# A change to a kernel

A Trainium2 kernel in Tile. Each change is traced through the code before it is run; then its result is given, and at the end why.

## The inputs

From the reference program:

~~~python
D_MODEL = 1024
BATCH = 1
SEQ = 512
DEPTH = 1
D_MIX = D_MODEL
D_LRU = D_MIX // 2
LRU_BLOCKS = 8
LRU_BLOCK = D_LRU // LRU_BLOCKS
CONV_WIDTH = 4
LRU_C = 8.0
N_HEADS = 8
N_KV_HEADS = 2
GQA_GROUP = N_HEADS // N_KV_HEADS
HEAD_DIM = (D_MIX - D_LRU) // N_HEADS
D_ATTN = N_HEADS * HEAD_DIM
WINDOW = 128
BLOCK_Q = 128
D_FF = 2816
RMS_EPS = 1e-6
D_IN = 2 * D_LRU + (N_HEADS + 2 * N_KV_HEADS) * HEAD_DIM
MASK_VALUE = -1e30
DEPTH_2 = 2
GRID_W = 64
CTX_LEN = 256
N_MIXERS = 4
D_FF_2 = -(-8 * D_MODEL // (3 * 256)) * 256
DEEPNORM_ALPHA = (2 * DEPTH_2) ** 0.25
DEEPNORM_BETA = (8 * DEPTH_2) ** -0.25
LN_EPS = 1e-5
ROPE_BASE = 10000.0
CHUNK = 64
NEG_INF = -1e30
RET_HEADS = 4
RET_DK = D_MODEL // RET_HEADS
RET_DV = 2 * RET_DK
NA_HEADS = 16
NA_DH = D_MODEL // NA_HEADS
NA_WIN_ROWS = 8
NA_WIN_COLS = 16
NA_QBLOCK_W = 16
NA_BAND_W = NA_QBLOCK_W + NA_WIN_COLS
MLA_HEADS = 16
MLA_NOPE = 64
MLA_ROPE = 32
MLA_V = 64
MLA_Q_LORA = 512
MLA_KV_LORA = 256
MLA_QBLOCK = 128
def setup_inputs(seed=0):
    out = dict(first_inputs(seed))
    for name, value in second_inputs(seed + 1).items():
        if name != "x":
            out[name + "_2"] = value
    return out
def setup_inputs(seed=0):
    import zlib
    import numpy as np
    out = dict(_drawn_inputs(seed))
    spreads = {}
    factors = {'b_rg': 23.322,
     'b_ig': 8.0,
     'ffn2_post_g': 3.373,
     'ada_b_2': 5.858,
     'ln_g_2': 2.856,
     'ln_b_2': 2.764,
     'na_rpb_2': 64.0}
    for name, (base, spread) in spreads.items():
        noise = np.random.default_rng([zlib.crc32(name.encode()), seed]).standard_normal(out[name].shape)
        drawn = base * np.exp(spread * noise) if base else spread * noise
        out[name] = __import__('jax').numpy.asarray(drawn.astype(out[name].dtype))
    for name, factor in factors.items():
        out[name] = (out[name] * factor).astype(out[name].dtype)
    return out
~~~

## The kernel

This version passes the check below. Parts that the changes do not touch are left out, as marked.

~~~python
import numpy as np
from contextlib import ExitStack
import concourse.bass as bass
import concourse.tile as tile
from concourse import mybir
from concourse.masks import make_identity
F = mybir.dt.float32
R = mybir.dt.float32r
AF = mybir.ActivationFunctionType
OP = mybir.AluOpType
AX = mybir.AxisListType
PSUM = bass.MemoryType.PSUM
P = 128
KT = 8
T = 512
TC = 256
NF = 22
RMS_EPS = 1e-6
LN_EPS = 1e-5
ALPHA = 4 ** 0.25
# ... lines 21 to 26 stand in the diff
STOP = None
def f32(ap):
    return ap.bitcast(F)
def parts(nk):
    n = -(-nk // 4)
    per = -(-nk // n)
    return [(i, min(i + per, nk)) for i in range(0, nk, per)]
class Weights:
# ... lines 35 to 40 left out
    def load(self, upto):
        while self.nd < min(upto, len(self.specs)):
            ap = self.specs[self.nd][1]
            n = ap.shape[1]
            t = self.pool.tile([P, 512], F, tag="wr", name=f"wr{self.nd}", bufs=self.nraw)
# ... lines 46 to 48 left out
    def split(self, upto):
        while self.ns < min(upto, len(self.specs)):
            tag, ap, held = self.specs[self.ns]
            if not held and self.live == self.nparts:
                break
            n = ap.shape[1]
            self.load(self.ns + self.nraw)
            t = self.raw.pop(self.ns)
            if held:
                h, l = self.slot(self.ns)
            else:
                h = self.pool.tile([P, 512], R, tag="wh", name=f"wh{self.ns}", bufs=self.nparts)
                l = self.pool.tile([P, 512], R, tag="wl", name=f"wl{self.ns}", bufs=self.nparts)
                self.live += 1
            self.nc.scalar.copy(h[:, :n], t[:, :n])
            e = self.nc.gpsimd if self.ns % 2 and self.ns > 8 else self.nc.vector
            e.tensor_tensor(out=l[:, :n], in0=t[:, :n], in1=f32(h[:, :n]), op=OP.subtract)
            self.parts[self.ns] = (h, l)
            self.ns += 1
    def pump(self):
        self.split(self.i + self.ahead)
        self.load(self.ns + self.nraw)
    def many(self, tag, n):
        i = self.i
        assert all(self.specs[i + j][0] == tag for j in range(n)), (self.specs[i][0], tag)
        self.split(i + n)
        self.i += n
        self.pump()
        if self.hook is not None:
            self.hook()
        return [self.parts.pop(i + j) for j in range(n)]
    def done(self, n):
        self.live -= n
def body(tc, d, out, vcol):
# ... lines 83 to 85 left out
    def spool(name, **kw):
        g = tc.tile_pool(name=name, bufs=1, reuse_waits="tile", **kw)
        p = g.__enter__()
        open_pools.append(g)
        return p
    def close():
        open_pools.pop().__exit__(None, None, None)
    specs = []
    def slabs(tag, ap, held=False):
        for i in range(ap.shape[0]):
            specs.append((tag, ap[i], held))
# ... lines 97 to 107 stand in the diff
    for m in range(4, 10):
        slabs("win", d["w_in"][m])
    slabs("bd", d["bd"])
    for m in range(10, 14):
        slabs("win", d["w_in"][m])
    slabs("wo", d["w_o"][:, 0])
    slabs("wo", d["w_o"][:, 1], True)
    ffn_specs("f2", CH_A)
    for h in range(4):
        for m in range(4):
            slabs("rqk", d["ret_qk"][h, m])
        if h:
            slabs("ro", d["ret_o"][h - 1])
        slabs("rv", d["ret_v"][h])
        for m in range(4):
            slabs("rg", d["ret_g"][h, m])
    slabs("ro", d["ret_o"][3], True)
    ffn_specs("g0", CH_B)
    for p in range(2):
        for m in range(2):
            slabs("nqk", d["na_qk"][p, m])
    slabs("nv", d["na_v"][0])
    for p in range(8):
        if 1 <= p < 7:
            for m in range(2):
                slabs("nqk", d["na_qk"][p + 1, m])
        if p % 2 and p < 7:
            slabs("nv", d["na_v"][(p + 1) // 2])
        if p % 2 == 0 and p > 0:
            slabs("no", d["na_o"][p // 2 - 1])
    slabs("no", d["na_o"][3])
    ffn_specs("g1", CH_A)
    base = spool("base")
    psm = spool("psm", space=PSUM)
    W = Weights(tc, base, specs, 4, 9, 4)
    def pmm():
        return psm.tile([P, 512], F, tag="mm", name="mm", bufs=4)
    def psmall():
        return psm.tile([P, 512], F, tag="sm", name="sm", bufs=2)
    def pax():
        return psm.tile([P, 512], F, tag="ax", name="ax", bufs=2)
    def t2(w=512):
        return base.tile([P, 512], F, tag="t2", name="t2", bufs=5)[:, :w]
    def tiny(n=8, tag="tiny", bufs=8):
        return base.tile([P, 16], F, tag=tag, name=tag, bufs=bufs)[:, :n]
    vec = base.tile([P, d["vec"].shape[1]], F, name="vec")
    ident = base.tile([P, P], F, name="ident")
    ones = base.tile([P, P], F, name="ones")
    mean_w = base.tile([P, P], F, name="mean_w")
# ... lines 157 to 162 left out
    aH = [base.tile([P, T], R, name=f"aH{k}") for k in range(KT)]
    aL = [base.tile([P, T], R, name=f"aL{k}") for k in range(KT)]
    acc = base.tile([P, T], F, name="acc")
    acc2 = base.tile([P, T], F, name="acc2")
    accc = base.tile([P, TC], F, name="accc")
    rpre = base.tile([P, T], F, name="rpre")
    def yc(k, shape=(P, T), dt=F):
        return base.tile(list(shape), dt, tag=f"yc{k}", name=f"yc{k}")
    def mm3(ps, wh, wl, xh, xl, start, stop):
        pe.matmul(ps, wh, xh, start=start, stop=False)
        pe.matmul(ps, wh, xl, start=False, stop=False)
        pe.matmul(ps, wl, xh, start=False, stop=stop)
    def job(ps, ws, xh, xl, cs, per=4, done=0):
        nk = len(xh)
        for k in range(nk):
            wh, wl = ws[k // per]
            ks = slice((k % per) * P, (k % per + 1) * P)
            mm3(ps, wh[:, ks], wl[:, ks], xh[k][:, cs], xl[k][:, cs], k == 0, k == nk - 1)
        W.done(done)
    def skewed(n, *stages):
        for s in range(n + len(stages) - 1):
# ... lines 184 to 186 left out
            yield
    def split(h, l, src):
        act.copy(h, src)
        dve.tensor_tensor(out=l, in0=src, in1=f32(h), op=OP.subtract)
    def mul(o, a, b):
        dve.tensor_tensor(out=o, in0=a, in1=b, op=OP.mult)
    def add(o, a, b, e=None):
        (e or dve).tensor_tensor(out=o, in0=a, in1=b, op=OP.add)
    def sub(o, a, b):
        dve.tensor_tensor(out=o, in0=a, in1=b, op=OP.subtract)
    def stt(o, a, s, b, op0, op1, e=None):
        (e or dve).scalar_tensor_tensor(out=o, in0=a, scalar=s, in1=b, op0=op0, op1=op1)
    def stat(a, w, n, eps, factor, res):
        nt = w // P
# ... lines 201 to 207 stand in the diff
        pool.tensor_tensor(out=r[:, :nt], in0=s[:, :nt], in1=mhalf[:, :nt], op=OP.pow)
        dg = base.tile([P, 512], F, tag="dg", name="dg", bufs=1)
        for j in range(nt):
            dve.tensor_scalar(out=dg[:, j * P : (j + 1) * P], in0=ident[:], scalar1=r[:, j : j + 1], scalar2=factor, op0=OP.mult, op1=OP.mult)
        yield
        pb = psmall()
        pe.matmul(pb[:, :w], ones[:], dg[:, :w], start=True, stop=True)
        res.append(pb[:, :w])
    def adv(ch, n=1):
        for _ in range(n):
            next(ch, None)
# ... lines 219 to 242 stand in the diff
            add(x[m][:, cs], x[m][:, cs], t)
        yield from skewed(KT, update, *after)
# ... lines 245 to 277 stand in the diff
        yield from skewed(KT, scaled, low)
# ... lines 279 to 302 stand in the diff
            for j in range(n - ctx_n, n):
                if len(cts) % 2 == 0:
                    pc = pax()
# ... lines 306 to 314 stand in the diff
        fs = spool("ffn")
        def h_slot(_=None):
            return tuple(fs.tile([P, T], R, tag=n, name=n, bufs=nh) for n in ("hH", "hL"))
# ... lines 318 to 327 stand in the diff
                for i in range(2):
                    if pend:
                        gu.append(pend.pop(0))
                        if ctx is not None:
                            guc.append(pendc.pop(0))
# ... lines 333 to 369 stand in the diff
            H, L = [a for a, _ in hs], [a for _, a in hs]
            Hc, Lc = [a for a, _ in hc], [a for _, a in hc]
            last = c == len(chunks) - 1
            wss = []
# ... lines 374 to 399 stand in the diff
        def evac(m, cs, ps, c):
            if c == 0:
                act.copy(y[m][:, cs], ps)
# ... lines 403 to 409 stand in the diff
        def new(w=8):
            n[0] += 1
            return base.tile([P, w], F, name=f"c{n[0]}")
        return new
    newv = vec_ops()
    def ada_work(todo):
        ap = spool("ada")
        cl = ap.tile([P, 1024], F, name="cl")
# ... lines 418 to 420 left out
        act.activation(out=cl[:], in_=cl[:], func=AF.Silu)
        act.activation(out=cc[:], in_=cc[:], func=AF.Silu)
# ... lines 423 to 428 left out
        def gen():
            load(0)
            yield
            for n, (l, i) in enumerate(todo):
                load(n + 1)
                t = tiles.pop(n)
                for c, m in ((cl, mlat), (cc, mctx)):
                    if m is mctx and l == 1 and i >= 16:
                        continue
                    junk = ap.tile([P, 1024], F, tag="junk", name="junk", bufs=1)
                    dve.scalar_tensor_tensor(out=junk[:], in0=t[:], scalar=1.0, in1=c[:], op0=OP.mult, op1=OP.mult, accum_out=m[:, l, i : i + 1])
                    yield
# ... lines 441 to 464 left out
        for cs in HALVES:
# ... lines 466 to 469 left out
    W.hook = hook_of(ada, 2)
    ch = ffn(start_chain(), CH_A, True, post_evac(y, len(CH_A) - 1), lambda cs: rms_chain(cs, y, "ffn1_post_g", 0.5, pre(cs, "mix_pre_g"), rpre_tail))
    W.hook = None
# ... lines 473 to 482 left out
    mx = spool("mix")
# ... lines 484 to 526 left out
        ps = pmm()
        job(ps[:], W.many("win", 2), aH, aL, ALL, done=2)
        return ps
    ps = win()
# ... lines 531 to 533 left out
    ps = win()
# ... lines 535 to 537 left out
    for j in range(4):
        ps = win()
# ... lines 540 to 545 left out
        if j == 0:
# ... lines 547 to 550 left out
            for i in range(2):
                h = slice(64 * i, 64 * i + 64)
                split(vH[i][:, :, h], vL[i][:, :, h], pt[:, :, h])
    bd = W.many("bd", 2)
    for c in range(4):
        h = mx.tile([P, T], R, tag="ptH", name="xcH", bufs=4)
        l = mx.tile([P, T], R, tag="ptL", name="xcL", bufs=4)
        split(h[:], l[:], xc[c])
        for i, (dst, b) in enumerate(((rg, "b_rg"), (ig, "b_ig"))):
            ps = pmm()
            ks = slice(c * P, (c + 1) * P)
            mm3(ps[:], bd[i][0][:, ks], bd[i][1][:, ks], h[:], l[:], True, True)
            act.activation(out=dst[c], in_=ps[:], func=AF.Sigmoid, bias=v(b, c))
    W.done(2)
    for c in range(4):
        th, a2 = t2(), t2()
        act.activation(out=th, in_=rg[c], func=AF.Tanh, scale=s8[:, c : c + 1])
        act.activation(out=a2, in_=rg[c], func=AF.Exp, scale=s16[:, c : c + 1])
        mul(ig[c], ig[c], xc[c])
        stt(xc[c], a2, 1.0, th, OP.add, OP.mult)
        act.activation(out=rg[c], in_=rg[c], func=AF.Exp, scale=s8[:, c : c + 1])
    for c in range(4):
        act.activation(out=xc[c], in_=xc[c], func=AF.Sqrt, scale=-1.0)
        mul(ig[c], ig[c], xc[c])
        dve.tensor_tensor_scan(out=xc[c], data0=rg[c], data1=ig[c], initial=0.0, op0=OP.mult, op1=OP.add)
    yl = xc
    for c in range(4):
        ps = win()
        t = t2()
        mul(t, ps[:], rpre[:])
# ... lines 581 to 592 stand in the diff
            qs, ks = slice(n * P, (n + 1) * P), slice(n * P, n * P + 256)
            for j in range(2):
                for a, b, st, sp in ((qH, kH, True, False), (qH, kL, False, False), (qL, kH, False, True)):
                    for i in range(2):
                        h = slice(64 * i, 64 * i + 64)
                        pe.matmul(pp[i][:, j], a[2 * jp + j][h, qs], b[h, ks], start=st, stop=sp)
            mk = mask[:, 0:1, :].broadcast_to([P, 2, 256])
            for i in range(2):
                stt(S[:, 4 * i + 2 * jp : 4 * i + 2 * jp + 2], pp[i], 0.125, mk, OP.mult, OP.add)
# ... lines 602 to 607 left out
        dve.tensor_scalar(out=mxx, in0=mxx, scalar1=-1.0, scalar2=None, op0=OP.mult)
        for i in range(8):
            act.activation(out=S[:, i], in_=S[:, i], func=AF.Exp, bias=mxx[:, i : i + 1], accum_out=den[:, i : i + 1])
        act.activation(out=es, in_=es, func=AF.Exp)
        add(den, den, es)
        dve.reciprocal(out=ri, in_=den)
        for i in range(8):
            dve.tensor_scalar(out=S[:, i], in0=S[:, i], scalar1=ri[:, i : i + 1], scalar2=None, op0=OP.mult)
# ... lines 616 to 618 left out
        for kt in kts:
            for i in range(2):
                pt = pax()
                for j in range(4):
                    pe.transpose(pt[:, j * P : (j + 1) * P], S[:, 4 * i + j, kt * P : (kt + 1) * P], ident[:])
                h = mx.tile([P, T], R, tag="ptH", name="ptH", bufs=4)
                l = mx.tile([P, T], R, tag="ptL", name="ptL", bufs=4)
                split(h[:], l[:], pt[:])
                b = n - 1 + kt
                pts.append((vH[i][:, b], vL[i][:, b], h, l))
                if len(pts) > 1:
                    vh, vl, h, l = pts[-2]
                    mm3(po[:], vh, vl, h[:], l[:], len(pts) == 2, False)
        vh, vl, h, l = pts[-1]
        mm3(po[:], vh, vl, h[:], l[:], False, True)
        act.copy(yat[:, :, n * P : (n + 1) * P], po.rearrange("p (j q) -> p j q", j=4))
# ... lines 635 to 645 stand in the diff
    slots = [(t[:, 2 * i], t[:, 2 * i + 1]) for t in big for i in range(2)]
    slots += [tuple(mx.tile([P, T], R, tag=n, name=n, bufs=4) for n in ("ptH", "ptL")) for _ in range(4)]
    W.slot = lambda _: slots.pop(0)
    for m in range(8):
        ps = pmm()
        job(ps[:], W.many("wo", 1), aH[:4], aL[:4], ALL, done=1)
# ... lines 652 to 658 stand in the diff
            act.copy(r_at[:], res[1])
        mul(y[m][:], ps[:], r_lru[:])
    chain1 = None
    mix_chain = lambda cs: rms_chain(cs, y, "mix_post_g", 1.0, pre(cs, "ffn2_pre_g"), rpre_tail)
    wss = []
    for cs in HALVES:
        for m in range(8):
            if len(wss) < 8:
                wss += W.many("wo", 1)
            else:
                W.pump()
            ps = pmm()
            job(ps[:, :256], wss[m : m + 1], aH[4:], aL[4:], cs)
# ... lines 672 to 678 stand in the diff
            chain1 = mix_chain(cs)
        else:
            finish(chain1)
    close()
    ch = mix_chain(HALVES[1])
    if STOP == "mix":
        finish(ch)
        return dump(x)
    ada = ada_work(todo[40:])
    W.hook = hook_of(ada, 2)
    def mod(tile_, l, i):
        return lambda m: tile_[:, l, 8 * i + m : 8 * i + m + 1]
    add(mlat[:, 0, 0:40], mlat[:, 0, 0:40], v("ada_b", 0, 40))
    add(mctx[:, 0, 0:40], mctx[:, 0, 0:40], v("ada_b", 0, 40))
    for t in (mlat, mctx):
        dve.tensor_scalar(out=t[:, 0, 8:16], in0=t[:, 0, 8:16], scalar1=1.0, scalar2=None, op0=OP.add)
        dve.tensor_scalar(out=t[:, 0, 32:40], in0=t[:, 0, 32:40], scalar1=1.0, scalar2=None, op0=OP.add)
    def modulate_in(cs):
        tt = {}
        def high(m):
            a = tt[m] = t2(cs.stop - cs.start)
            dve.tensor_scalar(out=a, in0=x[m][:, cs], scalar1=mod(mlat, 0, 1)(m), scalar2=mod(mlat, 0, 0)(m), op0=OP.mult, op1=OP.add)
            act.copy(aH[m][:, cs], a)
            act.activation(out=x[m][:, cs], in_=x[m][:, cs], func=AF.Copy, scale=ALPHA)
        def low(m):
            sub(aL[m][:, cs], tt.pop(m), f32(aH[m][:, cs]))
# ... lines 705 to 707 left out
    ch = ffn(ch, CH_A, True, post_evac(y, len(CH_A) - 1), lambda cs: rms_chain(cs, y, "ffn2_post_g", 0.5, modulate_in(cs), no_tail))
    W.hook = None
    finish(ada)
# ... lines 711 to 715 left out
    xcx = [l0.tile([P, TC], F, name=f"xc{k}") for k in range(KT)]
# ... lines 717 to 720 left out
    add(mlat[:, 1], mlat[:, 1], v("ada_b", 48, 48))
    add(mctx[:, 1, 0:16], mctx[:, 1, 0:16], v("ada_b", 48, 16))
    for t, r in ((mlat, (8, 32)), (mctx, (8,))):
        for c in r:
            dve.tensor_scalar(out=t[:, 1, c : c + 8], in0=t[:, 1, c : c + 8], scalar1=1.0, scalar2=None, op0=OP.add)
    def joined(mt, l, i, lm, scale_i, shift_i):
# ... lines 727 to 729 left out
        mul(a[:], g, s1)
        mul(c[:], b, s1)
        add(c[:], c[:], sh)
        return (lambda m: a[:, m : m + 1]), (lambda m: c[:, m : m + 1])
    def resid(l, i):
        a, c = newv(), newv()
        dve.tensor_scalar(out=a[:], in0=v("ln_g", 16 * l + 8 * i, 8), scalar1=ALPHA, scalar2=None, op0=OP.mult)
        dve.tensor_scalar(out=c[:], in0=v("ln_b", 16 * l + 8 * i, 8), scalar1=ALPHA, scalar2=None, op0=OP.mult)
# ... lines 738 to 743 left out
    cH, cL = [], []
    def ctx_in():
        for k in range(KT):
            t = yc(k, (P, 2, TC), R)
            cH.append(t[:, 0])
            cL.append(t[:, 1])
        for k in range(KT):
            a = t2(TC)
            dve.tensor_scalar(out=a, in0=xcx[k][:], scalar1=mod(mctx, 0, 1)(k), scalar2=mod(mctx, 0, 0)(k), op0=OP.mult, op1=OP.add)
            split(cH[k], cL[k], a)
# ... lines 754 to 776 stand in the diff
    nlg = rp.tile([P, 8], F, name="nlg")
    cb = rp.tile([P, 8], F, name="cb")
    nc.scalar.dma_start(out=nlg[:], in_=d["decay"].broadcast_to([P, 8]))
    act.activation(out=nlg[:], in_=nlg[:], func=AF.Exp)
    dve.tensor_scalar(out=lg[:], in0=nlg[:], scalar1=-1.0, scalar2=None, op0=OP.mult)
    evac_mix = res_evac(mod(mlat, 0, 2), mod(mctx, 0, 2), 1)
    def ret_out(h, yH, yL, ycH, ycL):
        for m in range(8):
            ws = W.many("ro", 1)
            ps = pmm()
            job(ps[:], ws, yH, yL, ALL)
            evac_mix(m, ALL, ps[:], 0)
            ct = pax()[:, :TC]
            job(ct, ws, ycH, ycL, CS, done=1)
            evac_mix(m, None, ct, 0)
    prev = None
    for h in range(4):
        if h:
            pss, cts = [], []
            for m in range(4):
                ws = W.many("rqk", 2)
                ps = pmm()
                job(ps[:], ws, aH, aL, ALL)
                pss.append(ps)
                if m % 2 == 0:
                    pc = pax()
                ct = pc[:, (m % 2) * TC : (m % 2 + 1) * TC]
                job(ct, ws, cH, cL, CS, done=2)
                cts.append(ct)
        rope = rp.tile([P, 2, T], F, tag="C", name="rope")
        nc.sync.dma_start(out=rope[:], in_=d["rope"])
        qk = []
        for n in range(2):
            p1, p2 = pss[2 * n : 2 * n + 2]
            if n == 0:
                oh = [rp.tile([P, T], R, tag=f"q{i}H", name="qH") for i in range(2)]
                ol = [rp.tile([P, T], R, tag=f"q{i}L", name="qL") for i in range(2)]
                oc = [rp.tile([P, 2, TC], R, tag=f"qc{i}", name="qc") for i in range(2)]
                hl = [(oh[i][:], ol[i][:]) for i in range(2)]
                hc = [(oc[i][:, 0], oc[i][:, 1]) for i in range(2)]
            else:
                oh = [rp.tile([P, T + TC], R, tag=f"k{i}H", name="kH") for i in range(2)]
                ol = [rp.tile([P, T + TC], R, tag=f"k{i}L", name="kL") for i in range(2)]
                hl = [(oh[i][:, :T], ol[i][:, :T]) for i in range(2)]
# ... lines 821 to 847 left out
        g2 = rp.tile([P, 2, T], F, tag="C", name="g2").rearrange("p a b -> p (a b)")[:, :896]
# ... lines 849 to 854 left out
        C = rp.tile([P, 2, T], F, tag="C", name="C")
# ... lines 856 to 866 left out
        for s, ps in enumerate(pvs):
            hh = rp.tile([P, 512], R, tag=f"v{s}H", name="vH")
            ll = rp.tile([P, 512], R, tag=f"v{s}L", name="vL")
            split(hh[:], ll[:], ps[:])
            vv.append((hh, ll))
        (ql, qc, _, _), (_, _, kh, kl) = qk
        def scores(s, qs, w):
            ps = pax()
            for i in range(2):
                mm3(ps[:, :w], kh[i][:, s * P : (s + 1) * P], kl[i][:, s * P : (s + 1) * P], *qs[i], i == 0, i == 1)
            return ps[:, :w]
        def weigh(ps, D):
            w = ps.shape[-1]
            t = t2(w)
            stt(t, ps, 1.0 / 16, D, OP.mult, OP.mult)
            hh = rp.tile([P, T], R, tag="attH", name="attH", bufs=2)[:, :w]
            ll = rp.tile([P, T], R, tag="attL", name="attL", bufs=2)[:, :w]
            split(hh, ll, t)
            return hh, ll
        pys = [pmm() for _ in range(4)]
        ps = scores(0, ql, T)
        for s in range(6):
            D = G[:, 384 - 128 * s : 896 - 128 * s] if s < 4 else C[:, s - 4]
            hh, ll = weigh(ps, D)
            if s < 5:
                ps = scores(s + 1, ql, T)
            for j in range(4):
                js = slice(j * P, (j + 1) * P)
                mm3(pys[j][:], vv[s][0][:, js], vv[s][1][:, js], hh, ll, s == 0, s == 5)
        pcx = [scores(4 + i, qc, TC) for i in range(2)]
        ac = [weigh(pcx[i], G[:, 384 - 128 * i : 640 - 128 * i]) for i in range(2)]
# ... lines 898 to 904 stand in the diff
            for i in range(2):
                mm3(pyc[j // 2][:, (j % 2) * TC : (j % 2 + 1) * TC], vv[4 + i][0][:, js], vv[4 + i][1][:, js], *ac[i], i == 0, i == 1)
        yrc = [rp.tile([P, 2, TC], F, tag=f"qc{i}", name="yrc") for i in range(2)]
# ... lines 908 to 917 stand in the diff
            ws = W.many("rg", 2)
            ps = pmm()
            job(ps[:], ws, aH, aL, ALL)
            ct = pax()[:, :TC]
            job(ct, ws, cH, cL, CS, done=2)
            if j == 0:
                adv(st, 2)
                finish(st)
                act.copy(rl[:, 0], res[0])
                adv(stc, 2)
                finish(stc)
                act.copy(rl[:, 1, CS], res[1])
            hh = rp.tile([P, T], R, tag=f"v{j}H", name="yH")
            ll = rp.tile([P, T], R, tag=f"v{j}L", name="yL")
            s = t2()
            act.activation(out=s, in_=ps[:], func=AF.Silu)
            pool.tensor_tensor(out=yr[j][:], in0=yr[j][:], in1=rl[:, 0], op=OP.mult)
            mul(s, s, yr[j][:])
            split(hh[:], ll[:], s)
            yH.append(hh)
            yL.append(ll)
            if j % 2 == 0:
                tt = [rp.tile([P, 2, TC], R, tag=f"v{4 + j // 2}{'HL'[i]}", name="ycx") for i in range(2)]
            hh, ll = tt[0][:, j % 2], tt[1][:, j % 2]
            s = t2(TC)
            act.activation(out=s, in_=ct, func=AF.Silu)
            mul(s, s, rl[:, 1, CS])
            mul(s, s, yrc[j // 2][:, j % 2])
            split(hh, ll, s)
            ycH.append(hh)
            ycL.append(ll)
        prev = (yH, yL, ycH, ycL)
        if h == 2:
            def slot(n):
                i = n - first_o
                if i < 2:
                    return tuple(rp.tile([P, T + TC], R, tag=f"k{i}{c}", name="wo") for c in "HL")
# ... lines 955 to 959 left out
                    t = rp.tile([P, 2, T], R, tag="C", name="wo")
                    return t[:, 0], t[:, 1]
                return tuple(rp.tile([P, 2, TC], R, tag=f"qc{i}", name="wo").rearrange("p a b -> p (a b)") for i in range(2))
            first_o = [n for n, x_ in enumerate(specs) if x_[0] == "ro"][-8]
            W.slot = slot
    yH, yL, ycH, ycL = prev
    chain1 = None
    wss = []
    for cs in HALVES:
        for m in range(8):
            if len(wss) < 8:
                wss += W.many("ro", 1)
            else:
                W.pump()
# ... lines 974 to 985 stand in the diff
            finish(chain1)
    close()
    ch = ln_lat(HALVES[1], j_l00, r_00)
    chc = ln_ctx(j_c00, r_00)
    if STOP == "mixl0":
        finish(ch)
        finish(chc)
        return dump(x)
    evac_f0 = res_evac(mod(mlat, 0, 5), mod(mctx, 0, 5), len(CH_B) - 1)
    ch = ffn(ch, CH_B, False, evac_f0, lambda cs: ln_lat(cs, j_l01, r_01), 4, (cH, cL), chc)
    chc = ln_ctx(j_c01, (None, None))
    if STOP == "l0":
        finish(ch)
        finish(chc)
        return dump(x)
    pss, cts = first_jobs("nqk", 4, ch, (cH, cL), 4, chc)
# ... lines 1002 to 1007 left out
    qs, ks, kcs, vbs, vcs, os_ = {}, {}, {}, {}, {}, {}
    def q_evac(p, ps):
        t = t2()
        act.activation(out=t.rearrange("p (c r q) -> p c r q", c=4, r=8), in_=ps.rearrange("p (r c q) -> p c r q", r=8, c=4), func=AF.Copy, scale=0.125)
        hh = na.tile([P, T], R, tag="qH", name="qH", bufs=2)
        ll = na.tile([P, T], R, tag="qL", name="qL", bufs=2)
        split(hh[:], ll[:], t)
        qs[p] = hh, ll
    def k_evac(p, ps, ct):
        hh = na.tile([P, T], R, tag="kH", name="kH", bufs=2)
        ll = na.tile([P, T], R, tag="kL", name="kL", bufs=2)
        split(hh[:], ll[:], ps)
        ks[p] = hh, ll
# ... lines 1021 to 1023 left out
    def qk_jobs(p):
        for m in range(2):
            ws = W.many("nqk", 2)
# ... lines 1027 to 1032 left out
            else:
                ct = pax()[:, :TC]
# ... lines 1035 to 1037 left out
    def v_jobs(g):
        ws = W.many("nv", 4)
        scr = dr.tile([T, 256], F, tag="scr", name="scr", bufs=2)
        vc = [na.tile([P, 2, 2, 192], R, tag="vc", name="vc", bufs=3) for _ in range(2)]
        for s in range(6):
# ... lines 1043 to 1045 left out
            for k in range(KT):
                wh, wl = ws[k // 2]
# ... lines 1048 to 1057 left out
            else:
                for i in range(2):
                    pool.memset(f32(vc[i][:, :, s - 4, 64:128]), 0.0)
                    src = ps[:, i * P : (i + 1) * P].rearrange("p (h f) -> p h f", h=2)
# ... lines 1062 to 1075 left out
    def out_jobs(g):
        oh, ol = [os_[2 * g + i][0] for i in range(2)], [os_[2 * g + i][1] for i in range(2)]
# ... lines 1078 to 1085 left out
    def attend(p):
# ... lines 1087 to 1090 left out
        for i in range(2):
            hd = 2 * p + i
            hs = slice(64 * i, 64 * i + 64)
# ... lines 1094 to 1130 left out
            def ctx_part(kt, first, last):
                pt = transposed(2 + kt)
                hh = na.tile([P, T], R, tag="pH", name="pH", bufs=2)
# ... lines 1134 to 1149 left out
        hh = na.tile([P, T], R, tag="oH", name="oH", bufs=2)
# ... lines 1151 to 1160 left out
    for p in range(8):
# ... lines 1162 to 1171 left out
        if p == 0:
            finish(v_jobs(0))
        for _ in at:
            adv(bg)
        finish(bg)
    oh, ol = [os_[6 + i][0] for i in range(2)], [os_[6 + i][1] for i in range(2)]
    chain1 = None
    wss = []
    for cs in HALVES:
        for m in range(8):
            if m % 2 == 0 and len(wss) < 4:
                wss += W.many("no", 1)
            else:
                W.pump()
            w = wss[m // 2]
            o = (m % 2) * 256
            ps = pmm()
            job(ps[:, :256], [(w[0][:, o : o + 256], w[1][:, o : o + 256])], oh, ol, cs, done=m % 2 if cs.stop == T else 0)
            evac_na(m, cs, ps[:, :256], 1)
            if chain1 is not None and m >= 1:
                adv(chain1, 1 if m < 4 else 3)
        if chain1 is None:
            chain1 = ln_lat(cs, j_l10, r_10)
        else:
            finish(chain1)
    close()
    close()
    ch = ln_lat(HALVES[1], j_l10, r_10)
    if STOP == "mixl1":
        finish(ch)
        return dump(x)
    evac_f1 = res_evac(mod(mlat, 1, 5), None, len(CH_A) - 1)
# ... lines 1204 to 1210 stand in the diff
    finish(ch)
    while open_pools:
        close()
def tiles_T(a):
    return np.ascontiguousarray(a.T.reshape(-1, P, a.shape[0]))
def slab8(w):
    n = w.shape[1] // P
    return np.ascontiguousarray(w.reshape(2, 4, P, n, P).transpose(3, 0, 2, 1, 4).reshape(n, 2, P, 512))
def slab_rows(w):
    nk, n = w.shape[0] // P, w.shape[1] // P
    return np.ascontiguousarray(w.reshape(nk, P, n, P).transpose(2, 1, 0, 3).reshape(n, P, nk * P))
def gu_tiles(w):
    return np.ascontiguousarray(slab8(w).reshape(2, NF, 2, P, 512).transpose(1, 0, 2, 3, 4).reshape(NF, 4, P, 512))
# ... lines 1224 to 1229 left out
def kernel(**inputs):
    import concourse.bacc as bacc
    from concourse.bass_utils import run_bass_kernel_spmd
    I = {k: np.asarray(a) for k, a in inputs.items()}
# ... lines 1234 to 1248 left out
        A[name + "_gu"] = gu_tiles(gu)
        for c, (f0, f1) in enumerate(chunks):
# ... lines 1251 to 1288 left out
    A["rpb"] = flat[idx]
    nm = np.full((P, 4, 32), NEG, np.float32)
    for cb in range(4):
        for qq in range(16):
            w0 = min(max(cb * 16 + qq - 8, 0), 48) - BAND0[cb]
            nm[qq::16, cb, max(w0, 0) : w0 + 16] = 0.0
    A["nmask"] = nm
    nc = bacc.Bacc("TRN2", target_bir_lowering=False, num_devices=1)
# ... lines 1297 to 1303 stand in the diff
    return np.ascontiguousarray(o.reshape(1024, T).T).reshape(1, T, 1024)
~~~

## The check

Each version is built for the chip and then run in the instruction-level simulator with its race detector on. The run must end, and the outputs must be finite and agree with the reference within bounds. A version can fail by a data race, a semaphore race, a deadlock, NaN or inf, wrong values, a read of memory that it has not written, or a refusal by the build. The simulator fills memory that was never written with NaN and refuses most reads of bytes that still belong to an earlier tile. Tile gives a tile its slot at its first write; tiles of one tag take their slots in the order in which the code first writes them, while other ready work may be reordered; a deadlock over slots is found when the kernel is built.

## Change 1, to the kernel above

~~~diff
--- before.py
+++ after.py
@@ -21,6 +21,7 @@
 NEG = -1e30
 CH_A = ((0, 9), (9, 18), (18, 22))
 CH_B = ((0, 5), (5, 10), (10, 15), (15, 19), (19, 22))
+LATE = 2
 ALL = slice(0, T)
 HALVES = (slice(0, 256), slice(256, 512))
 BAND0 = (0, 8, 24, 32)
@@ -97,11 +98,13 @@
     def ffn_specs(name, chunks):
         for c, (f0, f1) in enumerate(chunks):
             for f in range(f0, f1):
-                slabs("gu", d[name + "_gu"][f])
+                slabs("gu", d[name + "_gu"][f], f == 2 and chunks is CH_A)
             for m in range(8):
                 ap = d[f"{name}_dn{c}"][m]
                 for k0, k1 in parts(f1 - f0):
                     specs.append(("dn", ap[:, k0 * P : k1 * P], c == len(chunks) - 1))
+        for f in range(NF - LATE, NF):
+            slabs("gu", d[name + "_gu"][f])
     ffn_specs("f1", CH_A)
     for m in range(4):
         slabs("win", d["w_in"][m])
@@ -201,7 +204,8 @@
         yield
         ps = psmall()
         for j in range(nt):
-            pe.matmul(ps[:, j : j + 1], a[:, j * P : (j + 1) * P], ones[:, 0:1], start=True, stop=True)
+            for i, p in enumerate(a):
+                pe.matmul(ps[:, j : j + 1], p[:, j * P : (j + 1) * P], ones[:, 0:1], start=i == 0, stop=i == len(a) - 1)
         s = tiny(4)
         dve.tensor_scalar(out=s[:, :nt], in0=ps[:, :nt], scalar1=1.0 / n, scalar2=eps, op0=OP.mult, op1=OP.add)
         r = tiny(4)
@@ -219,24 +223,26 @@
     def finish(ch):
         for _ in ch:
             pass
-    def sq_acc(a, src, first):
-        if first:
-            act.activation(out=a, in_=src, func=AF.Square)
+    def both(cs):
+        return acc[:, cs], acc2[:, cs]
+    def sq_acc(a, src, m):
+        if m < 2:
+            act.activation(out=a[m], in_=src, func=AF.Square)
         else:
-            s = t2(a.shape[-1])
+            s = t2(src.shape[-1])
             act.activation(out=s, in_=src, func=AF.Square)
-            add(a, a, s, pool)
+            add(a[m % 2], a[m % 2], s, dve if m % 2 else pool)
     def pre(cs, g):
         def high(m):
             act.activation(out=aH[m][:, cs], in_=x[m][:, cs], func=AF.Copy, scale=v(g, m))
         def low(m):
             stt(aL[m][:, cs], x[m][:, cs], v(g, m), f32(aH[m][:, cs]), OP.mult, OP.subtract)
-            sq_acc(acc2[:, cs], x[m][:, cs], m == 0)
+            sq_acc(both(cs), x[m][:, cs], m)
         return high, low
     def rms_chain(cs, y, gpost, factor, after, tail):
         res = []
         w = cs.stop - cs.start
-        yield from stat(acc[:, cs], w, 1024, RMS_EPS, factor, res)
+        yield from stat(both(cs), w, 1024, RMS_EPS, factor, res)
         def update(m):
             t = t2(w)
             stt(t, y[m][:, cs], v(gpost, m), res[0], OP.mult, OP.mult)
@@ -245,33 +251,32 @@
         yield from tail(cs)
     def rpre_tail(cs):
         res = []
-        yield from stat(acc2[:, cs], cs.stop - cs.start, 1024, RMS_EPS, 1.0, res)
+        yield from stat(both(cs), cs.stop - cs.start, 1024, RMS_EPS, 1.0, res)
         act.copy(rpre[:, cs], res[0])
     def no_tail(cs):
         return
         yield
-    def ln_chain(z, a1, a2, oh, ol, w, scale, shift, xs, xb):
+    def ln_chain(z, a, oh, ol, w, scale, shift, xs, xb):
         yield
         pm = psmall()
-        pe.matmul(pm[:, :w], mean_w[:], a1, start=True, stop=True)
+        for i in range(2):
+            pe.matmul(pm[:, :w], mean_w[:], a[i], start=i == 0, stop=i == 1)
         for m in range(KT):
             sub(z[m], z[m], pm[:, :w])
-            sq_acc(a2, z[m], m == 0)
+            sq_acc(a, z[m], m)
             if m % 2:
                 yield
         res = []
-        yield from stat(a2, w, 1024, LN_EPS, 1.0, res)
+        yield from stat(a, w, 1024, LN_EPS, 1.0, res)
         tt = {}
         def scaled(m):
-            t = t2(w)
-            mul(t, z[m], res[0])
+            mul(z[m], z[m], res[0])
             if oh is not None:
-                a = t2(w)
-                dve.tensor_scalar(out=a, in0=t, scalar1=scale(m), scalar2=shift(m), op0=OP.mult, op1=OP.add)
-                act.copy(oh[m], a)
-                tt[m] = a
+                t = tt[m] = t2(w)
+                act.activation(out=t, in_=z[m], func=AF.Identity, scale=scale(m), bias=shift(m))
+                act.copy(oh[m], t)
             if xs is not None:
-                act.activation(out=z[m], in_=t, func=AF.Identity, scale=xs(m), bias=xb(m))
+                pool.tensor_scalar(out=z[m], in0=z[m], scalar1=xs(m), scalar2=xb(m), op0=OP.mult, op1=OP.add)
         def low(m):
             if oh is not None:
                 sub(ol[m], tt.pop(m), f32(oh[m]))
@@ -279,24 +284,17 @@
     def view(ts, cs):
         return [t[:, cs] for t in ts]
     def first_jobs(tag, n, chain, ctx_ops=None, ctx_n=0, ctx_chain=None):
-        wss, pss = [], []
+        wss, pss, cts = [], [], []
         for j in range(n):
-            ps = pmm()
+            ps = pmm() if j < 4 else pax()
             ws = W.many(tag, 2)
             wss.append(ws)
             pss.append(ps)
             job(ps[:, HALVES[0]], ws, aH, aL, HALVES[0])
+            if ctx_chain is not None:
+                adv(ctx_chain, 2)
             if chain is not None:
                 adv(chain)
-        if chain is not None:
-            finish(chain)
-        cs = HALVES[1]
-        for k in range(KT):
-            for ws, ps in zip(wss, pss):
-                wh, wl = ws[k // 4]
-                ks = slice((k % 4) * P, (k % 4 + 1) * P)
-                mm3(ps[:, cs], wh[:, ks], wl[:, ks], aH[k][:, cs], aL[k][:, cs], k == 0, k == KT - 1)
-        cts = []
         if ctx_ops is not None:
             if ctx_chain is not None:
                 finish(ctx_chain)
@@ -306,9 +304,19 @@
                 ct = pc[:, (len(cts) % 2) * 256 : (len(cts) % 2 + 1) * 256]
                 cts.append(ct)
                 job(ct, wss[j], ctx_ops[0], ctx_ops[1], slice(0, TC))
-        W.done(2 * n)
+                if chain is not None:
+                    adv(chain)
+        if chain is not None:
+            finish(chain)
+        cs = HALVES[1]
+        for k in range(KT):
+            for ws, ps in zip(wss, pss):
+                wh, wl = ws[k // 4]
+                ks = slice((k % 4) * P, (k % 4 + 1) * P)
+                mm3(ps[:, cs], wh[:, ks], wl[:, ks], aH[k][:, cs], aL[k][:, cs], k == 0, k == KT - 1)
+        W.done(2 * min(n, 4))
         return pss, cts
-    def ffn(chain, chunks, use_r, evac, chain_of, n_first=4, ctx=None, ctx_chain=None):
+    def ffn(chain, chunks, use_r, evac, chain_of, n_first=6, ctx=None, ctx_chain=None):
         n_last = chunks[-1][1] - chunks[-1][0]
         nh = max(max(b - a for a, b in chunks) + 1, 8 + n_last)
         nhc = max(b - a for a, b in chunks) + 1
@@ -318,10 +326,25 @@
         W.slot = h_slot
         def e2(w=512):
             return fs.tile([P, 512], F, tag="e2", name="e2", bufs=3)[:, :w]
-        pend, pendc = first_jobs("gu", n_first, chain, ctx, n_first, ctx_chain)
+        def act_h(g, u, cs, hh, hl):
+            w = g.shape[-1]
+            h, s = e2(w), e2(w)
+            if use_r and cs is not None:
+                t, s2 = t2(w), t2(w)
+                mul(t, g, rpre[:, cs])
+                act.activation(out=s, in_=t, func=AF.Silu)
+                pool.tensor_tensor(out=s2, in0=s, in1=rpre[:, cs], op=OP.mult)
+                mul(h, s2, u)
+            else:
+                act.activation(out=s, in_=g, func=AF.Silu)
+                mul(h, s, u)
+            split(hh, hl, h)
+        n_last = chunks[-1][1] - chunks[-1][0]
+        pend, pendc = first_jobs("gu", n_first, chain, ctx, n_first if ctx is not None else 0, ctx_chain)
         for c, (f0, f1) in enumerate(chunks):
             hs, hc = [], []
             for f in range(f0, f1):
+                cs = HALVES[0] if f >= NF - LATE else ALL
                 gu, guc = [], []
                 if ctx is not None and not pendc:
                     pc = pax()
@@ -333,37 +356,19 @@
                         continue
                     ps = pmm()
                     ws = W.many("gu", 2)
-                    job(ps[:], ws, aH, aL, ALL, done=0 if ctx is not None else 2)
+                    job(ps[:, cs], ws, aH, aL, cs, done=0 if ctx is not None else 2)
                     gu.append(ps)
                     if ctx is not None:
                         ct = pc[:, i * 256 : (i + 1) * 256]
                         job(ct, ws, ctx[0], ctx[1], slice(0, TC), done=2)
                         guc.append(ct)
-                g, u = gu
                 hh, hl = h_slot()
-                h = e2()
-                s = e2()
-                if use_r:
-                    t = t2()
-                    mul(t, g[:], rpre[:])
-                    act.activation(out=s, in_=t, func=AF.Silu)
-                    s2 = t2()
-                    pool.tensor_tensor(out=s2, in0=s, in1=rpre[:], op=OP.mult)
-                    mul(h, s2, u[:])
-                else:
-                    act.activation(out=s, in_=g[:], func=AF.Silu)
-                    mul(h, s, u[:])
-                split(hh[:], hl[:], h)
+                act_h(gu[0][:, cs], gu[1][:, cs], cs, hh[:, cs], hl[:, cs])
                 hs.append((hh, hl))
                 if ctx is not None:
-                    g, u = guc
                     hh = fs.tile([P, TC], R, tag="hcH", name="hcH", bufs=nhc)
                     hl = fs.tile([P, TC], R, tag="hcL", name="hcL", bufs=nhc)
-                    s = e2(TC)
-                    act.activation(out=s, in_=g, func=AF.Silu)
-                    h = e2(TC)
-                    mul(h, s, u)
-                    split(hh[:], hl[:], h)
+                    act_h(guc[0], guc[1], None, hh[:], hl[:])
                     hc.append((hh, hl))
             nk = f1 - f0
             ns, per = len(parts(nk)), parts(nk)[0][1]
@@ -374,26 +379,34 @@
             chain1 = None
             for cs in HALVES if last else (ALL,):
                 w = cs.stop - cs.start
+                if chain1 is not None:
+                    for f in range(NF - LATE, NF):
+                        gu = []
+                        for i in range(2):
+                            ps = pmm()
+                            job(ps[:, cs], W.many("gu", 2), aH, aL, cs, done=2)
+                            gu.append(ps[:, cs])
+                            adv(chain1, 2)
+                        act_h(gu[0], gu[1], cs, *(t[:, cs] for t in hs[f - f0]))
                 for m in range(8):
                     if len(wss) < 8:
                         wss.append(W.many("dn", ns))
                     else:
                         W.pump()
                     ps = pmm()
-                    with_c = ctx is not None and cs.stop == T
+                    with_c = ctx is not None and cs.start == 0
                     job(ps[:, :w], wss[m], H, L, cs, per, done=ns if not (last or with_c) else 0)
                     evac(m, cs, ps[:, :w], c)
                     if with_c:
                         ct = pax()[:, :TC]
                         job(ct, wss[m], Hc, Lc, slice(0, TC), per, done=0 if last else ns)
                         evac(m, None, ct, c)
-                    if chain1 is not None and m >= 1:
-                        adv(chain1, 1 if m < 4 else 3)
-                if chain1 is not None:
-                    finish(chain1)
-                elif last:
+                    if chain1 is not None:
+                        adv(chain1)
+                if last and chain1 is None:
                     chain1 = chain_of(cs)
             if last:
+                finish(chain1)
                 close()
                 return chain_of(HALVES[1])
     def post_evac(y, nc_last):
@@ -403,7 +416,7 @@
             else:
                 add(y[m][:, cs], y[m][:, cs], ps)
             if c == nc_last:
-                sq_acc(acc[:, cs], y[m][:, cs], m == 0)
+                sq_acc(both(cs), y[m][:, cs], m)
         return evac
     def vec_ops():
         n = [0]
@@ -581,12 +594,13 @@
         g = t2()
         act.activation(out=g, in_=t, func=AF.Gelu_apprx_tanh)
         mul(yl[c], yl[c], g)
-        sq_acc(acc2[:], yl[c], c == 0)
+        sq_acc(both(ALL), yl[c], c)
     for c in range(4):
         act.activation(out=aH[c][:], in_=yl[c], func=AF.Copy, scale=v("g_lru_out", c))
         stt(aL[c][:], yl[c], v("g_lru_out", c), f32(aH[c][:]), OP.mult, OP.subtract)
     S = mx.tile([P, 4, T], F, tag="R", name="S").rearrange("p a (b c) -> p (a b) c", b=2)
     yat = mx.tile([P, 4, T], F, tag="I", name="yat")
+    atsq = [mx.tile([P, T], F, name=f"atsq{i}") for i in range(2)]
     for n in range(4):
         for jp in range(2):
             pp = [pmm().rearrange("p (j s) -> p j s", j=2) for _ in range(2)]
@@ -635,11 +649,11 @@
     for c in range(4):
         act.activation(out=aH[4 + c][:], in_=yat[:, c], func=AF.Copy, scale=v("g_attn_out", c))
         stt(aL[4 + c][:], yat[:, c], v("g_attn_out", c), f32(aH[4 + c][:]), OP.mult, OP.subtract)
-        sq_acc(acc[:], yat[:, c], c == 0)
+        sq_acc(atsq, yat[:, c], c)
     r_lru = rpre
     r_at = mx.tile([P, T], F, name="r_at")
     res = []
-    chl = stat(acc2[:], T, 512, RMS_EPS, 1.0, res)
+    chl = stat(both(ALL), T, 512, RMS_EPS, 1.0, res)
     adv(chl, 2)
     y = [yc(k) for k in range(KT)]
     big = [mx.tile([P, 4, T], R, tag=n, name="wo" + n) for n in "RX"]
@@ -652,7 +666,7 @@
         if m == 0:
             finish(chl)
             act.copy(r_lru[:], res[0])
-            cha = stat(acc[:], T, 512, RMS_EPS, 1.0, res)
+            cha = stat(atsq, T, 512, RMS_EPS, 1.0, res)
             adv(cha, 2)
         if m == 2:
             finish(cha)
@@ -672,7 +686,7 @@
             t = t2(256)
             mul(t, ps[:, :256], r_at[:, cs])
             add(y[m][:, cs], y[m][:, cs], t, pool)
-            sq_acc(acc[:, cs], y[m][:, cs], m == 0)
+            sq_acc(both(cs), y[m][:, cs], m)
             if chain1 is not None and m >= 1:
                 adv(chain1, 1 if m < 4 else 3)
         if chain1 is None:
@@ -754,23 +768,25 @@
             pool.tensor_scalar(out=xcx[k][:], in0=xcx[k][:], scalar1=ALPHA, scalar2=None, op0=OP.mult)
         yield
     CS = slice(0, TC)
-    def sum_acc(a, src, first):
-        if first:
-            pool.tensor_copy(out=a, in_=src)
-        else:
-            add(a, a, src, pool)
+    def sum_acc(a, z, m):
+        e, o = (dve if m % 2 else pool), a[m % 2]
+        if m >= 2:
+            add(o, z(m - 2) if m < 4 else o, z(m), e)
+    def both_c():
+        return accc[:], rpre[:, CS]
     def res_evac(gl, gc, n_last):
         def evac(m, cs, ps, c):
-            z = xcx[m][:] if cs is None else x[m][:, cs]
+            zs = (lambda i: xcx[i][:]) if cs is None else (lambda i: x[i][:, cs])
+            z = zs(m)
             g = (gc if cs is None else gl)(m)
             stt(z, ps, g, z, OP.mult, OP.add)
             if c == n_last:
-                sum_acc(accc[:] if cs is None else acc[:, cs], z, m == 0)
+                sum_acc(both_c() if cs is None else both(cs), zs, m)
         return evac
     def ln_lat(cs, j, r):
-        return ln_chain(view(x, cs), acc[:, cs], acc2[:, cs], view(aH, cs), view(aL, cs), cs.stop - cs.start, *j, *r)
+        return ln_chain(view(x, cs), both(cs), view(aH, cs), view(aL, cs), cs.stop - cs.start, *j, *r)
     def ln_ctx(j, r):
-        return ln_chain([t[:] for t in xcx], accc[:], rpre[:, CS], cH, cL, TC, *j, *r)
+        return ln_chain([t[:] for t in xcx], both_c(), cH, cL, TC, *j, *r)
     pss, cts = first_jobs("rqk", 4, ch, (cH, cL), 4, ctx_in())
     rp = spool("ret")
     lg = rp.tile([P, 8], F, name="lg")
@@ -898,7 +914,7 @@
         yr = [rp.tile([P, T], F, tag=f"q{j // 2}{'HL'[j % 2]}", name="yr") for j in range(4)]
         for j in range(4):
             act.copy(yr[j][:], pys[j][:])
-            sq_acc(acc2[:], yr[j][:], j == 0)
+            sq_acc(both(ALL), yr[j][:], j)
         pyc = [psmall() for _ in range(2)]
         for j in range(4):
             js = slice(j * P, (j + 1) * P)
@@ -908,10 +924,10 @@
         for i in range(2):
             act.copy(yrc[i].rearrange("p a b -> p (a b)"), pyc[i][:])
             for a in range(2):
-                sq_acc(rpre[:, CS], yrc[i][:, a], i + a == 0)
+                sq_acc(both_c(), yrc[i][:, a], 2 * i + a)
         res = []
-        st = stat(acc2[:], T, 512, RMS_EPS, 1.0, res)
-        stc = stat(rpre[:, CS], TC, 512, RMS_EPS, 1.0, res)
+        st = stat(both(ALL), T, 512, RMS_EPS, 1.0, res)
+        stc = stat(both_c(), TC, 512, RMS_EPS, 1.0, res)
         rl = rp.tile([P, 2, T], F, tag="C", name="rl")
         yH, yL, ycH, ycL = [], [], [], []
         for j in range(4):
@@ -974,12 +990,12 @@
             ps = pmm()
             job(ps[:, :256], wss[m : m + 1], yH, yL, cs)
             evac_mix(m, cs, ps[:, :256], 1)
-            if chain1 is not None:
+            if chain1 is None:
                 ct = pax()[:, :TC]
                 job(ct, wss[m : m + 1], ycH, ycL, CS)
                 evac_mix(m, None, ct, 1)
-                if m >= 1:
-                    adv(chain1, 1 if m < 4 else 3)
+            else:
+                adv(chain1, 1 if m < 4 else 3)
         if chain1 is None:
             chain1 = ln_lat(cs, j_l00, r_00)
         else:
@@ -1204,7 +1220,7 @@
     g11 = lambda m: v("ln_g", 24, 8)[:, m : m + 1]
     b11 = lambda m: v("ln_b", 24, 8)[:, m : m + 1]
     def last_chain(cs):
-        yield from ln_chain(view(x, cs), acc[:, cs], acc2[:, cs], None, None, cs.stop - cs.start, None, None, g11, b11)
+        yield from ln_chain(view(x, cs), both(cs), None, None, cs.stop - cs.start, None, None, g11, b11)
         for k in range(KT):
             nc.sync.dma_start(out=out[k][:, cs], in_=x[k][:, cs])
     ch = ffn(ch, CH_A, False, evac_f1, last_chain)
@@ -1297,7 +1313,7 @@
     d = {k: nc.dram_tensor(f"in_{k}", a.shape, F, kind="ExternalInput").ap() for k, a in A.items()}
     out = nc.dram_tensor("out_0", (KT, P, T), F, kind="ExternalOutput").ap()
     with tile.TileContext(nc) as tc:
-        with tc.manual_schedule():
+        if True:
             body(tc, d, out, vcol)
     r = run_bass_kernel_spmd(nc, [{f"in_{k}": a for k, a in A.items()}], core_ids=[0])
     o = r.results[0]["out_0"]
~~~

### Trace

1. The hunks, in order.
- `LATE = 2`; `ffn_specs` holds the four "gu" slabs of f == 2 for `CH_A` and appends "gu" slabs for f = 20, 21 after the last "dn".
- `stat` sums a pair of tiles in one PSUM column; `both(cs)` pairs `acc`, `acc2`; `sq_acc` takes index m; the rms chains use the pair.
- `ln_chain`: two mean matmuls, `scaled` in place on `z`, the residual scale on `pool`.
- `first_jobs`: jobs j ≥ 4 use `pax()`; the context block moves ahead of half 1; `W.done(2 * min(n, 4))`.
- `ffn`: `n_first=6`, `act_h`, f ≥ 20 computed by halves, context "dn" jobs move to half 0.
- Mixer: new `atsq`. `sum_acc` paired; `both_c()` is `accc`, `rpre[:, CS]`. Retention statistics paired; last "ro" context jobs move to half 0.
- `tc.manual_schedule()` becomes `if True`.

2. Does the weight stream match the specs? For `CH_A` the six first jobs take 12 slabs: 8 unheld (f = 0, 1), 4 held (f = 2). `live` peaks at 9 with one prefetched slab; `done(8)` matches the 8 unheld. The late jobs take 4 × 2 "gu" slabs, the 8 appended, before the next tag. `CH_B` passes `n_first` = 4 and holds none. The tag assert holds.

3. Do "hH"/"hL" slots suffice? `CH_A`: nh = max(10, 12) = 12. Chunk 0 has 4 held slabs plus h tiles; the held ones are last read in half 1 of `first_jobs`, before any h tile, so 9 h tiles fit. Last chunk: 4 h plus 8 held "dn" (`parts(4)` gives ns = 1) is 12. `CH_B`: 3 + 8 = 11 = nh. Both fit exactly. Are the held f == 2 slabs prefetched under an older `W.slot`? They are offsets 8 to 11 of the ffn; `pump` reaches `i + 4` if the last constructor argument is `ahead` (lines 35 to 40 left out), so offsets 0 to 3 only. Closed on that reading.

4. PSUM in `first_jobs`. With n = 6: four "mm" and two "ax" tiles, equal to `bufs=4` and `bufs=2`; chains use "sm". Each bank gets a half-0 group, finished, then a half-1 group. The Trainium skill, "PSUM — Partial Sum Buffer", says a `first_mm` clears bits, not data, so finished half-0 sums survive. In `stat` each column's two matmuls complete before the next column starts. With context, n = 4: four "mm", two `pc` tiles, each holding two sequential groups.

5. Pairing of `acc`/`acc2`, traced in code order. `rms_chain`: `stat` reads `both(cs)`, then `pre.low` overwrites at m = 0, 1 and accumulates, then `rpre_tail` reads. Halves use disjoint columns. In the mixer, LRU squares stay in `both(ALL)` until `chl` reads them in `adv(chl, 2)`; attention uses `atsq`, written at c = 0, 1 before the adds. `sum_acc`: m = 2 gives z0+z2, m = 3 z1+z3, m = 4..7 add; all eight counted. `rpre[:, CS]` in layer 0 is free since `use_r` is False there. The retention `stc` reads `both_c()` before `evac_mix(..., 1)` overwrites it. Lines 441 to 469 (`start_chain`) are left out; if it uses `pre` and `rpre_tail` it follows the new pair.

6. Late halves. In the last chunk f = 20, 21 write `hh[:, 0:256]`; the half-0 "dn" jobs read only those columns. `chain1` rewrites `aH[:, half 0]` while the late jobs read `aH[:, half 1]` and `rpre[:, half 1]`, both still old because `chain_of(HALVES[1])` runs after return. Late `act_h` fills `hs[f - f0]` half 1 before the half-1 jobs: f − f0 = 2, 3 of 4 (`CH_A`), 1, 2 of 3 (`CH_B`). Context h tiles are computed whole in the first pass. For non-last chunks `ALL.start == 0` keeps `with_c`.

7. Can "t2" (5 slots) deadlock? Within a chain a `tt` tile is read by `low` one step later. Between, late `act_h` takes 2 and an `evac` 1: fewer than 5 allocations separate a write from its read, since `adv(chain1)` follows each m. In `first_jobs` two chains interleave, each step taking about one tile for `ln_chain`; `adv(ctx_chain, 2)` then `adv(chain)` stays under 5. `ctx_in` splits each tile at once.

8. Can "sm" (2 slots) or "dg" (1 slot) cycle? In the g0 ffn, `chc` and `ch` now interleave, both `ln_chain`. Trips: j = 0: ctx steps 1, 2 (alloc pmC = sm a, m = 0, 1); lat step 1. j = 1: ctx m = 2..5; lat step 2 (pmL = b, m = 0, 1). j = 2: ctx step 5 (m = 6, 7), step 6 (first yield of `stat`); lat m = 2, 3. j = 3: ctx step 7 allocates `ps` = c, needing a's slot, whose readers are all earlier; step 8 allocates `pb` = d. Slot of c is released after `tensor_scalar` reads it, so d can take it while b stays live. Lat step 4 reads b (m = 4, 5). `finish(ctx_chain)` reads d. Then lat step 5 ends b, step 7 allocates `ps`, step 8 `pb`. At most two live at a time (b with c, then b with d). With slots from a free pool this resolves; under a strict round-robin d would need b's slot, whose remaining readers `sub(z[m], ...)` do not depend on d: they need only `x` and pmL.

9. The "t2" tiles: tag order puts lat m = 4, 5 squares before ctx `scaled` tiles, but lat m = 6, 7 squares after them. `sub` for m = 6, 7, the readers of b, takes no "t2", so b can be released by reordering. With manual scheduling removed, the scheduler may move them; no cycle. The same pattern holds for the "nqk" `first_jobs`. "dg" of ctx is read by the matmul into d before lat allocates it.

10. Operand legality. `pool.tensor_scalar` works on SBUF `z` with SBUF pointer scalars; `mul(z, z, res[0])` has one PSUM input; `act.activation(Identity, scale, bias)` is SBUF to SBUF. In `act_h`, `pool` reads `s` and `rpre`, both SBUF. `oh` is computed from `z` before `pool` overwrites it, a tracked write after read. All operands start at partition 0.

11. Space. `atsq` adds 2 × 2048 = 4096 bytes per partition to "mix". The lines that allocate that pool are left out, so the total cannot be formed. The ffn pool is unchanged.

12. Weighing. No fault follows from the printed lines. The open risks are both build-time: the 4 KiB in "mix", and a slot deadlock under the automatic scheduler where pools are exactly full (nh = 12, "sm", "ax", "yc" tags shared between `y` and `cH`), along with `reuse_waits="tile"`, on which the Trainium skill does not say. The riskiest new access is the late half-1 read of `aH` and `rpre`, closed by `return chain_of(HALVES[1])`. A pass is forecast, with a deadlock next most likely.

Verdict before the run: it passes the check (chance of passing: 57 in 100).

### Result

The version deadlocked.

~~~text
DeadlockException: Deadlock detected!
Tile wh359_10175 (needed by I-10177, InstTensorCopy from kernel.py::64) is waiting for a slot of tag 'wh' of pool 'base' (bufs=9); all of that tag's slots are held by wh350_9328, wh351_9334, wh352_9381, wh353_9387, wh354_9663, wh355_9669, wh356_9748, wh357_9754, wh358_9797.
Tile wr363_10179 (needed by I-10180, InstDMACopy from kernel.py::47) is waiting for a slot of tag 'wr' of pool 'base' (bufs=4); all of that tag's slots are held by wr359_9673, wr360_9752, wr361_9758, wr362_9801.
Tile yc0_9699 (needed by I-9709, InstTensorCopy from kernel.py::192) is waiting for a slot of tag 'yc0' (without tag= or offset=, a tile's tag is its name) of pool 'base' (bufs=1); all of that tag's slots are held by yc0_5252.
Tile yc1_9700 (needed by I-9714, InstTensorCopy from kernel.py::192) is waiting for a slot of tag 'yc1' (without tag= or offset=, a tile's tag is its name) of pool 'base' (bufs=1); all of that tag's slots are held by yc1_5253.
Tile g2_10386 (needed by I-10387, InstDMACopy from kernel.py::865) is waiting for a slot of tag 'C' of pool 'ret' (bufs=1); all of that tag's slots are held by rope_10121.
Tile yc2_9701 (needed by I-9719, InstTensorCopy from kernel.py::192) is waiting for a slot of tag 'yc2' (without tag= or offset=, a tile's tag is its name) of pool 'base' (bufs=1); all of that tag's slots are held by yc2_5254.
Tile yc3_9702 (needed by I-9724, InstTensorCopy from kernel.py::192) is waiting for a slot of tag 'yc3' (without tag= or offset=, a tile's tag is its name) of pool 'base' (bufs=1); all of that tag's slots are held by yc3_5255.
Tile t2_9732 (needed by I-9733, InstTensorScalarPtr from kernel.py::766) is waiting for a slot of tag 't2' (without tag= or offset=, a tile's tag is its name) of pool 'base' (bufs=5); all of that tag's slots are held by t2_9707, t2_9712, t2_9717, t2_9722, t2_9727.
[cut]
~~~

## Trying a fix

The messages about yc0_9699 to yc3_9702 and t2_9732 form one cycle. At j = 0, `adv(ctx_chain, 2)`, added by the change, runs `ctx_in` before the latent chain's updates. t2_9707 to t2_9727 are the tiles of k = 0 to 4; their `split` must first write `cH[k]`, whose slots yc0_5252 onward still belong to `y`. The half-1 `update(m)` of `rms_chain` reads `y[m]`, but takes its own "t2" after those five tiles and t2_9732 (k = 5). The wh359, wr363 and g2_10386 lines follow from stalled jobs; the rest is cut. The cycle breaks if every read of `y` precedes `ctx_in`. Delegating to `ch` inside it does that and keeps the shared interleaving; the other two context calls use `ln_ctx`, which allocates no "yc" tile.

~~~diff
--- before.py
+++ after.py
@@ -758,4 +758,5 @@
     cH, cL = [], []
     def ctx_in():
+        yield from ch
         for k in range(KT):
             t = yc(k, (P, 2, TC), R)
~~~

Each trip now advances `ch` by three steps, two through `ctx_in`, and `finish(ctx_chain)` exhausts it before any "yc" tile is allocated for `cH`. All updates then take "t2" before the context tiles, and the context jobs still follow. No tile or byte is added. The remaining risk is a fault the deadlock hid: the interleaved `ln_ctx` and `ln_lat` chains on two "sm" slots, the exactly full "hH" tags, or a race in later blocks. Chance of passing: 77 in 100.

The patched version passed the check.

The run confirms that the deadlock is gone; the patched version was not run on a chip. For the check, the patch cures the fault: reads of `y` are issued before any `cH` tile takes its slot. It gives up issuing `ctx_in` among the latent chain's steps, and drains the chain's `high` and `low` stages first too. No other place needs mending. The change's remaining hunks passed together; none was tested alone.

## Why change 1 failed

Tiles of one tag are first written in code order, a rule stated with the check; a tile first written earlier may therefore wait on a slot only if its release needs no later tile of a tag that it blocks. Before the change, `finish(chain)` stood ahead of `finish(ctx_chain)` in `first_jobs`, so the updates took their scratch tiles first.

On a chip. The build stops while the instructions are being ordered, so no program exists and nothing reaches a chip.

The trace in hindsight. Step 7 went wrong: "`ctx_in` splits each tile at once." It assumed that a `split` issued next can also run next, without checking that its outputs have a slot. The same step said that `adv(ctx_chain, 2)` then `adv(chain)` "stays under 5", counting `ln_chain` only; `ctx_in` takes eight "t2" tiles in one step. The printed code shows the lone `yield` after the k loop, the `yc` definition, and `t = t2(w)` in `update`.

Steps 8 and 9 traced the g0 and "nqk" calls of `first_jobs` and never the "rqk" call. Step 12 listed ""yc" tags shared between `y` and `cH`" as an open risk and did not follow it; its "No fault follows from the printed lines" was false. Step 9 put the lat m = 4, 5 squares before the ctx `scaled` tiles, but ctx step 8 runs on into `skewed` and writes the tile of `scaled(0)` first; that slip did not cause the deadlock. The patched version keeps the interleaving of the two `ln_chain` generators that step 8 examined, and it passed.

To carry over. When a change moves one generator ahead of another, trace every call site, and for each tile it first writes under a tag whose slots can all be held find the last use of the holder whose slot it must take. If that use is now issued later and needs a tile of a tag that the moved code can fill, count the blocked tiles against that tag's `bufs`.
